# A change to a kernel

A Trainium2 kernel in Tile. Each change is traced through the code before it is run; then its result is given, and at the end why.

## The inputs

From the reference program:

~~~python
D_MODEL = 1024
BATCH = 1
SEQ = 512
DEPTH = 1
CHUNK = 64
Q_BLOCK = 128
GLA_HEADS = 4
GLA_DK = 128
GLA_DV = 256
GLA_LOWRANK = 16
GLA_GATE_TEMP = 16.0
MLA_HEADS = 8
MLA_Q_LORA = 384
MLA_KV_LORA = 256
MLA_NOPE = 128
MLA_ROPE = 64
MLA_V = 128
ROPE_THETA = 10000.0
D_FF = ((8 * D_MODEL // 3 + 255) // 256) * 256
NORM_EPS = 1e-6
IN_SPLITS = (
    GLA_HEADS * GLA_DK,
    GLA_HEADS * GLA_DK,
    GLA_HEADS * GLA_DV,
    GLA_HEADS * GLA_DV,
    GLA_LOWRANK,
    MLA_Q_LORA,
    MLA_KV_LORA,
    MLA_ROPE,
)
D_IN = sum(IN_SPLITS)
GLA_WIDTH = GLA_HEADS * GLA_DV
MLA_WIDTH = MLA_HEADS * MLA_V
HEAD_DIM = 64
N_FOX_HEADS = 8
N_SB_HEADS = 8
FOX_WIDTH = N_FOX_HEADS * HEAD_DIM
SB_WIDTH = N_SB_HEADS * HEAD_DIM
MIX_WIDTH = FOX_WIDTH + SB_WIDTH
IN_COLS = 3 * FOX_WIDTH + 3 * SB_WIDTH + N_FOX_HEADS
N_MEM = 256
N_MEM_HEADS = 4
MEM_HEAD_DIM = D_MODEL // N_MEM_HEADS
D_FF_2 = ((8 * D_MODEL // 3 + 255) // 256) * 256
CONV_WIDTH = 3
EPS = 1e-6
def setup_inputs(seed=0):
    out = dict(first_inputs(seed))
    for name, value in second_inputs(seed + 1).items():
        if name != "x":
            out[name + "_2"] = value
    return out
def setup_inputs(seed=0):
    import zlib
    import numpy as np
    out = dict(_drawn_inputs(seed))
    spreads = {}
    factors = {'gla_norm': 3.02,
     'q_norm': 8.0,
     'kv_norm': 8.0,
     'b_gate': 7.509,
     'post_mix_norm': 3.037,
     'pre_ffn_norm': 3.015,
     'post_ffn_norm': 4.167,
     'attn_norm_g_2': 4.108,
     'fox_out_g_2': 7.683,
     'sb_out_g_2': 7.824,
     'xattn_norm_g_2': 8.0,
     'mem_norm_g_2': 8.0,
     'ffn_norm_g_2': 6.653,
     'conv_b_2': 7.044,
     'final_norm_g_2': 2.789}
    for name, (base, spread) in spreads.items():
        noise = np.random.default_rng([zlib.crc32(name.encode()), seed]).standard_normal(out[name].shape)
        drawn = base * np.exp(spread * noise) if base else spread * noise
        out[name] = __import__('jax').numpy.asarray(drawn.astype(out[name].dtype))
    for name, factor in factors.items():
        out[name] = (out[name] * factor).astype(out[name].dtype)
    return out
~~~

## The kernel

This version passes the check below. Parts that the changes do not touch are left out, as marked.

~~~python
from collections import deque
from contextlib import ExitStack
import numpy as np
import concourse.bass as bass
import concourse.tile as tile
from concourse import mybir
from concourse._compat import with_exitstack
F32 = mybir.dt.float32
F32R = mybir.dt.float32r
I32 = mybir.dt.int32
AF = mybir.ActivationFunctionType
ALU = mybir.AluOpType
AX = mybir.AxisListType
P = 128
T = 512
NT = T // P
DM = 1024
KD = DM // P
FF = 2816
KF = FF // P
NMEM = 256
EPS = 1e-6
BIG = 1e30
TWO_PI = 6.283185307179586
_VECS = [
    ("pre_mix", 8), ("q_norm", 3), ("kv_norm", 2), ("b_gate", 16), ("gla_norm", 2),
    ("post_mix", 8), ("pre_ffn", 8), ("post_ffn", 8), ("attn_norm", 8), ("fox_g", 4),
    ("sb_g", 4), ("xattn", 8), ("mem_norm", 8), ("ffn_norm", 8), ("final", 8),
    ("b_forget", 1), ("conv_w0", 44), ("conv_w1", 44), ("conv_w2", 44), ("conv_b", 44),
]
VOFF = {}
_o = 0
for _n, _w in _VECS:
    VOFF[_n] = _o
    _o += _w
NV = _o
_CONSTS = [
    ("ident", 128), ("later", 128), ("incl", 128), ("strict", 128), ("nstrict", 128),
    ("ones", 128), ("chunk", 14), ("sel", 8), ("invf", 1), ("sgn", 1),
    ("mchunk", 512), ("mcausal", 512),
]
COFF = {}
_o = 0
for _n, _w in _CONSTS:
    COFF[_n] = _o
    _o += _w
NC_ = _o
@with_exitstack
def two_blocks(ctx: ExitStack, tc: tile.TileContext, d, dbg=None):
    nc = tc.nc
    V, S, G, PE = nc.vector, nc.scalar, nc.gpsimd, nc.tensor
    NSLOT, NHALF = 84, 14
    cst = ctx.enter_context(tc.tile_pool(name="cst", bufs=1))
    ar = ctx.enter_context(tc.tile_pool(name="ar", bufs=1))
    dr = ctx.enter_context(tc.tile_pool(name="dr", bufs=1, space=bass.MemoryType.DRAM))
    pp = ctx.enter_context(tc.tile_pool(name="pp", bufs=1, space=bass.MemoryType.PSUM))
    spare = deque(range(NSLOT))
    spare_half = deque(range(NHALF))
    owner = {}
    low = [NSLOT]
    def A(name, dt=F32, cols=T):
        if cols > 256 or len(spare_half) < 3:
            i = spare.popleft()
            low[0] = min(low[0], len(spare))
            ap = ar.tile([P, T], dt, tag="slot%d" % i, name=name)[:, :cols]
            owner[id(ap)] = (spare, i, ap, name)
        else:
            i = spare_half.popleft()
            ap = ar.tile([P, 256], dt, tag="half%d" % i, name=name)[:, :cols]
            owner[id(ap)] = (spare_half, i, ap, name)
        return ap
    def free(*xs):
        for x in xs:
            if isinstance(x, (tuple, list)):
                free(*x)
            else:
                home, i = owner.pop(id(x))[:2]
                home.append(i)
    def ring(pool, n, shape, name, dt=F32):
        tiles = [pool.tile(shape, dt, name="%s%d" % (name, i)) for i in range(n)]
        at = [0]
        def take():
            at[0] += 1
            return tiles[(at[0] - 1) % n]
        return take
    banks = [pp.tile([P, T], F32, name="bank%d" % i) for i in range(8)]
    rings = {}
    def share(**kw):
        for name, which in kw.items():
            rings[name] = deque(which)
    def bank(name):
        i = rings[name].popleft()
        rings[name].append(i)
        return banks[i]
    MM, AT, OP, ST = (lambda: bank("mm")), (lambda: bank("at")), (lambda: bank("op")), (lambda: bank("st"))
    share(mm=(0, 1, 2, 3, 4), at=(5, 6), op=(7,), st=(5, 6))
    RAW = ring(ar, 3, [P, 1024], "wr")
    SMALL = ring(cst, 32, [P, 8], "sm")
    RTOK = ring(cst, 16, [P, NT], "rtok")
    def small(w):
        return SMALL()[:, :w]
    def f(ap):
        return ap.bitcast(F32)
    def hi_lo(hi, lo, src, scale=None, eh=None, el=None):
        eh, el = eh or S, el or V
        if eh is G:
            r = G.tensor_scalar(hi, src, 1.0 if scale is None else scale, 0.0, ALU.mult, ALU.add)
        elif scale is None:
            r = S.copy(hi, src) if eh is S else V.tensor_copy(hi, src)
        else:
            r = S.activation(hi, src, AF.Copy, scale=scale)
        if scale is None:
            q = el.tensor_tensor(lo, src, f(hi), ALU.subtract)
        else:
            q = V.scalar_tensor_tensor(lo, src, scale, f(hi), ALU.mult, ALU.subtract)
        return r.ins, q.ins
    made, hold, hold2 = [], [], []
    share_w, turn = [0], [0]
    def pair(name, src, scale=None, cols=T, eh=None, el=None):
        hi, lo = A(name + "h", F32R, cols), A(name + "l", F32R, cols)
        made[:] = hi_lo(hi[:, :cols], lo[:, :cols], src, scale, eh, el)
        return hi, lo
    table = {"name": None, "load": None, "last": []}
    TABLES = {"exp_ln": "natural_log_exp_and_others", "exp_tanh": "exp_and_others",
              "silu": "silu_and_others", "sin": "trig_and_small"}
    def order(later, earlier):
        tc.add_manual_dep(later, earlier.name,
                          mybir.DependencyInfo(mybir.DependencyClass.NoSync, mybir.DependencyReason.DATA),
                          reason="table of functions")
    def act(name, out, in_, func, **kw):
        if table["name"] != name:
            load = S.preload_act_table_set(TABLES[name])
            for i in table["last"]:
                order(load.ins, i)
            table.update(name=name, load=load.ins, last=[])
        r = S.activation(out, in_, func, **kw)
        order(r.ins, table["load"])
        table["last"].append(r.ins)
        return r
    def wload(src):
        n = src.shape[-1]
        raw = RAW()
        nc.sync.dma_start(raw[:, :n], src)
        ws = []
        for c in range(0, n, T):
            turn[0] += 1
            ws.append(pair("w", raw[:, c:min(c + T, n)], None, min(T, n - c),
                           el=G if share_w[0] and turn[0] % share_w[0] == 0 else None))
            for later, earlier in zip(made, hold):
                order(later, earlier)
        return ws
    def wtile(w, n, kt, k0=0):
        step = 8
        ws = []
        for c0 in range(0, kt, step):
            ws.append(wload(w[n, :, (k0 + c0) * P:(k0 + min(kt, c0 + step)) * P]))
        return step, ws
    def wpart(wt, k):
        step, ws = wt
        hi, lo = ws[k // step][k % step // 4]
        s = slice(k % step % 4 * P, (k % step % 4 + 1) * P)
        return hi[:, s], lo[:, s]
    def mm3(ps, a, b, first, last):
        (ah, al), (bh, bl) = a, b
        r = PE.matmul(ps, lhsT=ah, rhs=bh, start=first, stop=False)
        PE.matmul(ps, lhsT=ah, rhs=bl, start=False, stop=False)
        PE.matmul(ps, lhsT=al, rhs=bh, start=False, stop=last)
        return r.ins
    def lin(w, n, hs, cols=T, k0=0, after=None):
        kt = len(hs)
        ps = MM()
        wt = wtile(w, n, kt, k0)
        for k in range(kt):
            r = mm3(ps[:, :cols], wpart(wt, k), hs[k], k == 0, k == kt - 1)
            if k == 0 and after:
                order(r, after)
        free(wt[1])
        return ps
    def lin_group(w, ns, hs, wts=None):
        kt = len(hs)
        pss = [MM() for _ in ns]
        wts = wts or [wtile(w, n, kt) for n in ns]
        for k in range(kt):
            for ps, wt in zip(pss, wts):
                mm3(ps, wpart(wt, k), hs[k], k == 0, k == kt - 1)
        free([wt[1] for wt in wts])
        return pss
    def lin_tok(w, b, hs, nt=NT):
        pss = [MM() for _ in range(nt)]
        for k0 in range(0, len(hs), 2):
            ws = wload(w[b, :, k0 * T:(k0 + 2) * T])
            for k in (k0, k0 + 1):
                for t in range(nt):
                    tok_step(pss[t], hs[k], t, ws[k - k0], k == 0, k == len(hs) - 1)
            free(ws)
        return pss
    def tok_step(ps, h, t, w, first, last):
        q = slice(t * P, (t + 1) * P)
        return mm3(ps, (h[0][:, q], h[1][:, q]), w, first, last)
    HALVES = (slice(0, 256), slice(256, 512))
    def seven_sums(b0, b1):
        h0, h1 = HALVES
        u, v = A("t12"), A("t34")
        V.tensor_tensor(u[:, h0], b0[:, h1], b0[:, h0], ALU.subtract)
        V.tensor_tensor(u[:, h1], b1[:, h1], u[:, h0], ALU.subtract)
        V.tensor_tensor(v[:, h0], b1[:, h1], b0[:, h1], ALU.subtract)
        V.tensor_tensor(v[:, h1], b1[:, h0], u[:, h1], ALU.subtract)
        return repair(u), repair(v)
    def seven(w, na, nb, hs, ts, out):
# ... lines 210 to 218 left out
        a21, a22 = [o[:, :n_] for o in own]
        def cols(p, c):
            return p[0][:, c], p[1][:, c]
        def ps_for(a, b):
            ps = MM()
            for k in range(half):
                mm3(ps[:, :256], (a[0][:, k * P:(k + 1) * P], a[1][:, k * P:(k + 1) * P]), b(k),
                    k == 0, k == half - 1)
            free(a)
            return ps[:, :256]
        def plus(ps, x):
            o = A("u", F32, 256)
            V.tensor_tensor(o[:, :256], ps, x[:, :256], ALU.add)
            return o
        def summed(x, y, op):
            o = A("s", F32, n_)
            V.tensor_tensor(o[:, :n_], x, y, op)
            return o
# ... lines 237 to 261 left out
        free(own)
        out(nb, ps_for(w7, lambda k: cols(ts[k][1], h1)), u3[:, :256], h0)
        free(u3)
    def rsqrt(y, src, scale):
        v = small(y.shape[1])
        V.tensor_scalar(v, src, scale, EPS, ALU.mult, ALU.add)
        G.tensor_tensor(y, v, minus_half[:, :y.shape[1]], ALU.pow)
    class Stat:
        def __init__(self, n, cols=T, esq=None, eadd=None, late=False):
            self.n, self.cols, self.acc, self.late, self.wait = n, cols, {}, late, {}
            self.esq, self.eadd = esq or S, eadd or V
            self.R, self.r = None, RTOK()
            self.sums, self.turns = {}, {}
        def add(self, src, c=None):
            c = c or slice(0, self.cols)
            w = c.stop - c.start
            q = A("sq", F32, w)
            if self.esq is S:
                i = S.activation(q[:, :w], src, AF.Square)
                if hold2:
                    order(i.ins, hold2[0])
            else:
                self.esq.tensor_tensor(q[:, :w], src, src, ALU.mult)
            if self.late:
                q, self.wait[c.start] = self.wait.get(c.start), q
            if q is None:
                return
            if c.start not in self.acc:
                self.acc[c.start] = q
            else:
                acc = self.acc[c.start][:, :w]
                i = self.eadd.tensor_tensor(acc, acc, q[:, :w], ALU.add)
                if hold2:
                    order(i.ins, hold2[1])
                free(q)
        def done(self, c=None, direct=False):
            c = c or slice(0, self.cols)
            w = c.stop - c.start
            t0, nt = c.start // P, w // P
            acc = [self.acc.pop(c.start)] + ([self.wait.pop(c.start)] if self.late else [])
            ps = ST()
            for t in range(nt):
                for q in acc:
                    i = PE.matmul(ps[:, 2 * t:2 * t + 2], lhsT=q[:, t * P:(t + 1) * P], rhs=C("ones")[:, 0:2],
                                  start=q is acc[0], stop=q is acc[-1])
            self.sums[c.start] = i.ins
            free(acc)
            r = self.r[:, t0:t0 + nt]
            rsqrt(r, ps[:, 0:2 * nt:2], 1.0 / self.n)
            pb = ST()
            for t in range(nt):
                i = PE.transpose(pb[:, t * P:(t + 1) * P], r[:, t:t + 1].broadcast_to([P, P]), C("ident"))
            self.turns[c.start] = i.ins
            if direct:
                return pb[:, :w]
            if self.R is None:
                self.R = A("R")
            S.copy(self.R[:, c], pb[:, :w])
            return self.R, self.r
    vec = cst.tile([P, NV], F32, name="vec")
    nc.scalar.dma_start(vec[:, 0:8], d["vec"][:, 0:8])
    nc.scalar.dma_start(vec[:, 8:], d["vec"][:, 8:])
    zero = cst.tile([P, P], F32, name="zero")
    V.memset(zero, 0.0)
    for i in range(8):
        PE.matmul(banks[7][:, 0:P], lhsT=zero, rhs=zero, start=True, stop=True)
    xs = [A("x") for k in range(KD)]
    w01 = [RAW() for n in range(2)]
    def load_x(ks, xs):
        for k in ks:
            nc.sync.dma_start(xs[k], d["xT"][k])
    def load_w01(c):
        for n in range(2):
            nc.sync.dma_start(w01[n][:, c], d["w1T"][n, :, c])
    PARTS = (slice(0, 256), slice(256, 512), slice(512, 1024))
    for i, ks in enumerate(((0,), (1,), (2, 3), (4, 5, 6, 7))):
        load_x(ks, xs)
        if i < 3:
            load_w01(PARTS[i])
    con = cst.tile([P, NC_], F32, name="con")
    nc.sync.dma_start(con, d["con"])
    minus_half = cst.tile([P, 8], F32, name="minus_half")
    V.memset(minus_half, -0.5)
    one = cst.tile([P, 1], F32, name="one")
    V.memset(one, 1.0)
    def C(name):
        i = COFF[name]
        return con[:, i:i + dict(_CONSTS)[name]]
    def vcol(name, i=0, n=1):
        return vec[:, VOFF[name] + i:VOFF[name] + i + n]
    half_bg = cst.tile([P, 16], F32, name="half_bg")
    V.tensor_scalar(half_bg, vcol("b_gate", 0, 16), 0.5, None, ALU.mult)
    half_gn = cst.tile([P, 2], F32, name="half_gn")
    V.tensor_scalar(half_gn, vcol("gla_norm", 0, 2), 0.5, None, ALU.mult)
    def const_r(name):
        c = C(name)
        o = cst.tile([P, c.shape[1]], F32R, name=name + "_r")
        V.tensor_copy(o, c)
        return o
    later_r, incl_r, ones_r = const_r("later"), const_r("incl"), const_r("ones")
    ident_r, nstrict_r, sel_r = const_r("ident"), const_r("nstrict"), const_r("sel")
    chunk_r = const_r("chunk")
    def normed(src_tiles, gain, n, before=None, **kw):
        st = Stat(n, **kw)
        hs = []
        for k, x in enumerate(src_tiles):
            if before:
                before(k)
            hs.append(pair("h", x, vcol(gain, k)))
        for x in src_tiles:
            st.add(x)
        return hs, st
    def evac(ps, name, Rt, scale=None, cols=T):
        o = A(name)
        if scale is None:
            V.tensor_tensor(o[:, :cols], ps[:, :cols], Rt[:, :cols], ALU.mult)
        else:
            V.scalar_tensor_tensor(o[:, :cols], ps[:, :cols], scale, Rt[:, :cols], ALU.mult, ALU.mult)
        return o
    def repair(x, cols=T, eh=None, el=None):
        p = pair("pr", x[:, :cols], None, cols, eh, el)
        free(x)
        return p
    def last_halves(ns, wts, hs, out, after=None, stat=None, at=(0, 0)):
        marks = []
        for c in HALVES:
            step = 0
            for n, wt in zip(ns, wts):
                ps = MM()
                for k, (hh, hl) in enumerate(hs):
                    r = mm3(ps[:, :256], wpart(wt, k), (hh[:, c], hl[:, c]), k == 0, k == len(hs) - 1)
                    for m, earlier in marks:
                        if step == m or step > m and k == 0:
                            order(r, earlier)
                    step += 1
                out(n, ps[:, :256], c)
            if after:
                after(c)
                if stat and c.start == 0:
                    marks = [(at[0], stat.sums[0]), (at[1], stat.turns[0])]
        free([wt[1] for wt in wts])
    def first_halves(at, ns, wts, hs, st, out, before=None, tok=None, tok_out=None):
        for i, c in enumerate(HALVES):
            st.done(c)
            ts = range(2 * i, 2 * i + 2) if tok else ()
            tps = [MM() for t in ts]
            pss = [MM() for n in ns]
            last = len(hs) - 1
            def after(r, step):
                for m, earlier in marks:
                    if m == step:
                        order(r, earlier)
            def tok_k(k, step):
                for t, ps in zip(ts, tps):
                    after(tok_step(ps, hs[k], t, tok[k], k == 0, k == last), step)
            def lin_k(k, j, step):
                hh, hl = hs[k]
                after(mm3(pss[j][:, :256], wpart(wts[j], k), (hh[:, c], hl[:, c]), k == 0, k == last), step)
            if i == 0:
                marks = [(at[0], st.sums[0]), (at[1], st.turns[0])]
                if before:
                    marks.append((at[2], before.turns[256]))
                for k in range(len(hs)):
                    tok_k(k, k)
                    for j in range(len(ns)):
                        lin_k(k, j, k)
            else:
                marks = [(at[3], st.sums[256]), (at[4], st.turns[256])]
                for k in range(len(hs)):
                    tok_k(k, k - len(hs))
                for j in range(len(ns)):
                    for k in range(len(hs)):
                        lin_k(k, j, j if k == 0 else None)
            for t, ps in zip(ts, tps):
                tok_out(t, ps)
            for j, n in enumerate(ns):
                out(n, pss[j][:, :256], c)
        free([wt[1] for wt in wts])
        free(tok or [])
    def chained(src, gain, n, step=None):
        hs = [(A("hh", F32R), A("hl", F32R)) for _ in src]
        st = Stat(n, esq=S, eadd=G)
        for c in HALVES:
            steps, los = [], []
            for k, x in enumerate(src):
                steps.append(step(k, c) if step else [])
                hold[:] = hi_lo(hs[k][0][:, c], hs[k][1][:, c], x[:, c], vcol(gain, k))
                los.append(hold[1])
                st.add(x[:, c], c)
            if step:
                line = []
                for k in range(KD + 2):
                    line += steps[k] if k < KD else []
                    line += [los[k - 2]] if k > 1 else []
                for later, earlier in zip(line[1:], line):
                    order(later, earlier)
        return hs, st
# ... lines 459 to 469 left out
        c2 = float(np.float32(round((TWO_PI - c1) * 2 ** 19) / 2 ** 19))
# ... lines 471 to 484 left out
        sel = A("sel")
# ... lines 486 to 501 left out
    def rope(x, rows=P):
        rot = A("rot")
        for b in range(0, rows, 64):
            S.copy(rot[b:b + 32], x[b + 32:b + 64])
            S.copy(rot[b + 32:b + 64], x[b:b + 32])
        G.tensor_tensor(rot[:rows], rot[:rows], sinT[:rows], ALU.mult)
        V.tensor_tensor(x[:rows], x[:rows], cosT[:rows], ALU.mult)
        V.tensor_tensor(x[:rows], x[:rows], rot[:rows], ALU.add)
        free(rot)
# ... lines 511 to 553 left out
    for t in range(NT):
# ... lines 555 to 557 left out
        PE.matmul(dp, lhsT=later_r, rhs=nh, start=True, stop=False)
        PE.matmul(dp, lhsT=later_r, rhs=nlo, start=False, stop=True)
        E_ = A("E")
# ... lines 561 to 566 left out
    dec = cst.tile([P, 32], F32, name="dec")
# ... lines 568 to 570 left out
    for hd in range(4):
# ... lines 572 to 581 left out
    share(mm=(0, 1, 2, 3), at=(4, 5, 6, 7), op=())
# ... lines 583 to 588 left out
    def gla_inputs(hf):
        vs = [pair("v", ps, rt[:, t:t + 1]) for t, ps in enumerate(lin_tok(d["w1K"], 1 + hf, hs))]
        qs = [repair(evac(lin(d["w1T"], 6 + hd, hs), "q", R, 128 ** -0.5)) for hd in (2 * hf, 2 * hf + 1)]
        return vs, qs
# ... lines 593 to 667 left out
    def gate(n):
        z = evac(lin(d["w_gate"], n, hs), "gate", R)
        act("exp_tanh", z, z, AF.Tanh, scale=0.5, bias=half_bg[:, n:n + 1])
        return z
    share(mm=(0, 1, 2, 3), at=(4, 5, 6), op=(7,), st=(4, 5, 6))
    away = []
    for n in range(KD):
        g = gate(KD + n)
        o = dr.tile([P, T], F32, name="away%d" % n)
# ... lines 677 to 680 left out
    def softmax(ps, w, mask):
        s, p = A("sc", F32, w), A("p", F32, w)
        mn, su = small(1), small(1)
        V.tensor_tensor_reduce(s[:, :w], ps[:, :w], mask, 1.0, BIG, ALU.add, ALU.min, mn)
        act(table_exp[0], p[:, :w], s[:, :w], AF.Exp, bias=mn, scale=-1.0, accum_out=su)
        free(s)
        V.reciprocal(su, su)
        if table_exp[0] == "exp_tanh":
            V.tensor_scalar(p[:, :w], p[:, :w], su, None, ALU.mult)
        else:
            S.activation(p[:, :w], p[:, :w], AF.Copy, scale=su)
        return p
    def transposed(ps_tiles, b):
        tp = AT()
        for i in range(b, NT):
            PE.transpose(tp[:, i * P:(i + 1) * P], ps_tiles[i][:, b * P:(b + 1) * P], C("ident"))
        return pair("pt", tp[:, b * P:], cols=T - b * P)
# ... lines 698 to 711 left out
    def place(o, rows, src, a):
        nc.sync.dma_start(f(o[rows]), f(src[a]))
    HALF = (slice(0, 64), slice(64, 128))
    def stacked(p, hh):
        o = A("stk", F32R)
        for rows, src in zip(HALF, p):
            place(o, rows, src, HALF[hh])
        return o
    def mla_pair(hp):
        x = evac(lin(d["w_uq"], 8 + hp, cqs), "qpe", Rq, mscale)
        rope(x)
        xp = repair(x)
        Q2 = [stacked(xp, hh) for hh in range(2)]
        free(xp)
        vb = []
        for t, ps in enumerate(lin_tok_half(d["w_ukvV"], hp // 2, ckvs, hp % 2)):
            v = A("v", F32R)
            hi_lo(v[:, 0:256], v[:, 256:512], ps[:, 0:256], rkv[:, t:t + 1])
            vb.append(v)
        return Q2, vb
    def mla_qk(hd):
        qn = repair(evac(lin(d["w_uq"], hd, cqs), "qn", Rq, mscale))
        kn = repair(evac(lin(d["w_ukvK"], hd, ckvs), "kn", Rkv))
        return qn, kn
    def mla_scores(Q2, qn, kn):
        pt = []
        for i in range(NT):
            w = (i + 1) * P
            q = slice(i * P, (i + 1) * P)
            ps = AT()
            mm3(ps[:, :w], (qn[0][:, q], qn[1][:, q]), (kn[0][:, :w], kn[1][:, :w]), True, False)
            PE.matmul(ps[:, :w], lhsT=Q2[:, q], rhs=K2a[:, :w], start=False, stop=False)
            PE.matmul(ps[:, :w], lhsT=Q2[:, q], rhs=K2b[:, :w], start=False, stop=True)
            pt.append(softmax(ps, w, C("mchunk")[:, T - w:]))
        free(Q2, qn, kn)
        return pt
    def mla_values(pt, vb, hh):
        op = OP()
        for b in range(NT):
            ph, pl = transposed(pt, b)
            free(pt[b])
            sl = slice(b * P, T)
            mm3(op[:, sl], (vb[b][:, hh * P:(hh + 1) * P], vb[b][:, 256 + hh * P:256 + (hh + 1) * P]),
                (ph[:, :T - b * P], pl[:, :T - b * P]), b == 0, b == NT - 1)
            free(ph, pl)
        if hh == 1:
            free(vb)
        return pair("om", op)
# ... lines 760 to 762 left out
    Rq, _ = stq.done()
# ... lines 764 to 775 left out
    def mix_a(n):
        ps = lin(d["w_o_gla"], n, ogs)
        V.scalar_tensor_tensor(mix[n], mix[n], 1.0, ps, ALU.add, ALU.mult)
    oms = []
    last = None
    for hd in range(8):
# ... lines 782 to 785 left out
        last = cur
# ... lines 787 to 820 left out
    def post_norm(fs, st, gain, xs):
        def step(k, c):
            r = V.scalar_tensor_tensor(fs[k][:, c], fs[k][:, c], vcol(gain, k), st.R[:, c], ALU.mult, ALU.mult)
            q = (G if k % 2 else V).tensor_tensor(xs[k][:, c], xs[k][:, c], fs[k][:, c], ALU.add)
            if c.stop == T:
                free(fs[k])
                if k == KD - 1:
                    free(st.R)
            return [r.ins] if k % 2 else [r.ins, q.ins]
        return step
# ... lines 831 to 834 left out
    def mixed_out(n, ps, c):
        st.add(ps, c)
        S.copy(fs[n][:, c], ps)
    def both(out):
        def whole(n, ps):
            for c in HALVES:
                out(n, ps[:, c], c)
        return whole
# ... lines 843 to 846 left out
    share(mm=(0, 1, 2, 3, 4, 5), at=(6, 7), op=(), st=(6, 7))
# ... lines 848 to 850 left out
    HF = KF // 2
    firsts = {}
    def first_out(n, ps, c):
        if c.start == 0:
            firsts[n] = A("z")
        V.tensor_tensor(firsts[n][:, c], ps, sth.R[:, c], ALU.mult)
    first_halves((6, 7, 3, 2, 4), range(6), ws, hs, sth, first_out, st)
    R = sth.R
    fs = [None] * KD
    hid = []
    def fs_first(n, ps):
        fs[n] = A("f")
        S.copy(fs[n], ps)
    st = Stat(DM)
    def fs_add(n, ps, c):
        V.tensor_tensor(fs[n][:, c], fs[n][:, c], ps, ALU.add)
        st.add(fs[n][:, c], c)
    def gated(zg, zu):
        act("silu", zg, zg, AF.Silu)
        V.tensor_tensor(zu, zu, zg, ALU.mult)
        free(zg)
        hid.append(repair(zu))
# ... lines 873 to 878 left out
    def normed_sums(k, gain, R):
        b = []
        for j in (k, k + KD // 2):
            x = A("n")
            V.scalar_tensor_tensor(x, xs[j], vcol(gain, j), R, ALU.mult, ALU.mult)
            ns[j] = pair("n", x)
            b.append(x)
        ts.append(seven_sums(*b))
        free(b)
# ... lines 888 to 895 left out
    def seven_pair(w, na, nb):
        o = {na: A("z"), nb: A("z")}
        def out(n, ps, u, c):
            V.tensor_tensor(o[n][:, c], ps, u, ALU.add)
        seven(w, na, nb, ns, ts, out)
        return o[na], o[nb]
    share(mm=range(8), at=(), op=(), st=())
# ... lines 903 to 920 left out
    share(mm=(0, 1, 2, 3, 4, 5), at=(6, 7), op=(), st=(6, 7))
    def down_last(w, hid, out, after, ahead=None, nl=2, stat=None, at=(0, 0)):
        k0 = KF - len(hid)
        for n in range(KD - nl):
            both(out)(n, lin(w, n, hid, k0=k0))
        wl2 = [wtile(w, n, KF - k0, k0) for n in range(KD - nl, KD)]
        if ahead:
            ahead()
        last_halves(range(KD - nl, KD), wl2, hid, out, after, stat, at)
        free(hid)
    v2ws, qkws = [], []
    def ahead():
        for k in range(0, KD, 2):
            v2ws.extend(wload(d["w2V"][0, :, k * T:(k + 2) * T]))
        qkws.extend(wtile(d["w2T"], n, KD) for n in (0, 4))
    down_last(d["w_fd"], hid, fs_add, st.done, ahead, 3, st, (5, 14))
    hs, sth = chained(xs, "attn_norm", DM, post_norm(fs, st, "post_ffn", xs))
    def value_tile(t, ps):
        row = []
        for hf in range(2):
            v2 = A("v2", F32R)
            vv = v2.rearrange("p (h s x) -> p h s x", h=4, s=2)
            src = ps[:, hf * 256:(hf + 1) * 256].rearrange("p (h x) -> p h x", h=4)
            S.activation(vv[:, :, 0, :], src, AF.Copy, scale=sth.r[:, t:t + 1])
            V.scalar_tensor_tensor(vv[:, :, 1, :], src, sth.r[:, t:t + 1], f(vv[:, :, 0, :]),
                                   ALU.mult, ALU.subtract)
            row.append(v2)
        return row
    mk = []
    mv = [[None, None], [None, None]]
    def memory_values(b):
        for t, ps in enumerate(lin_tok(d["w_mv"], b, memk, 2)):
            mv[t][b] = pair("mv", ps, rm[:, t:t + 1])
    def memory_keys(n, after=None):
        x = evac(lin(d["w_mk"], n, memk, NMEM, 0, after), "mk", Rm, None, NMEM)
        if n % 2 == 0:
            mk.append((A("mkh", F32R), A("mkl", F32R)))
        cs = slice((n % 2) * NMEM, (n % 2 + 1) * NMEM)
        hi_lo(mk[-1][0][:, cs], mk[-1][1][:, cs], x[:, :NMEM])
        free(x)
    fvals = []
    firsts = {}
    def first_qk(n, ps, c):
        if c.start == 0:
            firsts[n] = A("fq")
        if n == 0:
            V.scalar_tensor_tensor(firsts[n][:, c], ps, -0.125, sth.R[:, c], ALU.mult, ALU.mult)
        else:
            V.tensor_tensor(firsts[n][:, c], ps, sth.R[:, c], ALU.mult)
    first_halves((7, 7, 5, 0, 1), (0, 4), qkws, hs, sth, first_qk, st, v2ws, lambda t, ps: fvals.append(value_tile(t, ps)))
    share(mm=(0, 1, 2, 3), at=(4, 5, 6), op=(7,), st=(4, 5, 6))
    R = sth.R
    table_exp[0] = "exp_ln"
# ... lines 974 to 981 left out
    for k in range(KD):
        for part in range(2):
            PE.matmul(ps[0:40], lhsT=wfr[:, 40 * k:40 * k + 40], rhs=hs[k][part],
                      start=k + part == 0, stop=k + part == KD)
    zf, ef = A("zf"), A("ef")
    S.copy(ef[0:8], ps[32:40])
# ... lines 988 to 1001 left out
    def doubled(p, hh):
        out = []
        for src in p:
            o = A("dbl", F32R)
            for rows in HALF:
                place(o, rows, src, HALF[hh])
            out.append(o)
        return out
    def pv2_step(op, vals, hd, b, pr):
        cols = slice((hd % 4) * P, (hd % 4 + 1) * P)
        sl = slice(b * P, T)
        v2 = vals[b][hd // 4][:, cols]
        PE.matmul(op[:, sl], lhsT=v2, rhs=pr[0][:, :T - b * P], start=(b == 0), stop=False)
        r = PE.matmul(op[:, sl], lhsT=v2, rhs=pr[1][:, :T - b * P], start=False, stop=(b == NT - 1))
        return r.ins
    def pv2_out(op, hd, o):
        tmp = A("tmp")
        S.copy(tmp[0:64], op[64:128])
        hh = hd % 2
        V.tensor_tensor(o[64 * hh:64 * hh + 64], op[0:64], tmp[0:64], ALU.add)
        free(tmp)
    def sb_keep(q2, kst, b):
        w = T - b * P
        sl = slice(b * P, T)
        dg = slice(b * P, (b + 1) * P)
        z = AT()
        PE.matmul(z[:, :w], lhsT=kst[:, dg], rhs=q2[0][:, sl], start=True, stop=False)
        PE.matmul(z[:, :w], lhsT=kst[:, dg], rhs=q2[1][:, sl], start=False, stop=False)
        PE.matmul(z[:, :P], lhsT=ident_r, rhs=nstrict_r, start=False, stop=True)
        e = A("e", F32, w)
        S.activation(e[:, :w], z[:, :w], AF.Abs)
        act("exp_ln", e[:, :w], e[:, :w], AF.Exp, scale=-1.0)
        act("exp_ln", e[:, :w], e[:, :w], AF.Ln, bias=one)
        V.scalar_tensor_tensor(e[:, :w], z[:, :w], 0.0, e[:, :w], ALU.max, ALU.add)
        lh, ll = A("lkh", F32R, w), A("lkl", F32R, w)
        V.tensor_scalar(lh[:, :w], e[:, :w], -1.0, None, ALU.mult)
        V.scalar_tensor_tensor(ll[:, :w], e[:, :w], -1.0, f(lh[:, :w]), ALU.mult, ALU.subtract)
        free(e)
        return lh, ll
    def sb_values(hd, lks, q2, kst, op, b):
        w = T - b * P
        sl = slice(b * P, T)
        dg = slice(b * P, (b + 1) * P)
        z = AT()
        PE.matmul(z[:, :w], lhsT=kst[:, dg], rhs=q2[0][:, sl], start=True, stop=False)
        PE.matmul(z[:, :w], lhsT=kst[:, dg], rhs=q2[1][:, sl], start=False, stop=False)
        for b2 in range(b, NT):
            lt = incl_r if b2 == b else ones_r
            for part in lks[b2]:
                PE.matmul(z[:, (b2 - b) * P:w], lhsT=lt, rhs=part[:, :T - b2 * P], start=False, stop=False)
        PE.matmul(z[:, :P], lhsT=ident_r, rhs=nstrict_r, start=False, stop=True)
        free(lks[b])
        a = A("aw", F32, w)
        act("exp_ln", a[:, :w], z[:, :w], AF.Exp)
        ah, al = A("ah", F32R, w), A("al", F32R, w)
        hi_lo(ah[:, :w], al[:, :w], a[:, :w])
        free(a)
        r = pv2_step(op, svals, hd, b, (ah, al))
        free(ah, al)
        return r
    def fox_scores(hd, qst, k2):
        pt = []
        for i in range(NT):
            w = (i + 1) * P
            q = slice(i * P, (i + 1) * P)
            ps = AT()
            PE.matmul(ps[:, :w], lhsT=qst[:, q], rhs=k2[0][:, :w], start=True, stop=False)
            PE.matmul(ps[:, :w], lhsT=qst[:, q], rhs=k2[1][:, :w], start=False, stop=False)
            PE.matmul(ps[:, :w], lhsT=sel_r[:, hd:hd + 1].broadcast_to([P, P]), rhs=cf[:, :w],
                      start=False, stop=True)
            pt.append(softmax(ps, w, C("mcausal")[:, T - w:]))
        free(qst, k2)
        return pt
    def fox_values(hd, pt, o):
        op = OP()
        for b in range(NT):
            pr = transposed(pt, b)
            free(pt[b])
            pv2_step(op, fvals, hd, b, pr)
            free(pr)
        pv2_out(op, hd, o)
    def fox_inputs(hp):
        if hp:
            xq = evac(lin(d["w2T"], hp, hs), "fq", R, -0.125)
            xk = evac(lin(d["w2T"], 4 + hp, hs), "fk", R)
        else:
            xq, xk = firsts[0], firsts[4]
        pq, pk = repair(xq), repair(xk)
        out = [(stacked(pq, hh), doubled(pk, hh)) for hh in range(2)]
        free(pq, pk)
        return out
    def sb_raw(hp):
        xq = evac(lin(d["w2T"], 8 + hp, hs), "sq", R, 0.125)
        xk = evac(lin(d["w2T"], 12 + hp, hs), "sk", R)
        return xq, xk
    def sb_inputs(xq, xk):
        pq, pk = repair(xq), repair(xk)
        out = [(doubled(pq, hh), stacked(pk, hh)) for hh in range(2)]
        free(pq, pk)
        return out
    def half_out(os_, off, Ro, ns):
        for n in ns:
            y = evac(lin(d["w_out2"], n, os_, k0=off), "y", Ro)
            V.tensor_tensor(xs[n], xs[n], y, ALU.add)
            free(y)
    fo, so = [], []
    stf, sts = Stat(512, esq=S, eadd=V), Stat(512, esq=S, eadd=V)
    def closing(os_, st, gain):
        def close(hd, o):
            if hd % 2 == 1:
                st.add(o)
                os_.append(pair("bo", o, vcol(gain, hd // 2)))
                free(o)
        return close
    close = closing(fo, stf, "fox_g")
    fin = [fox_inputs(0)]
    sraw = []
    last, o = None, None
    for hd in range(8):
        if hd == 1:
            memk, Rm, rm = memory()
        pt = fox_scores(hd, *fin[hd // 2][hd % 2])
        if last:
            fox_values(*last)
            close(last[0], last[2])
        if hd % 2 == 0:
            o = A("fo")
            if hd < 6:
                fin.append(fox_inputs(hd // 2 + 1))
            else:
                svals = [value_tile(t, ps) for t, ps in enumerate(lin_tok(d["w2V"], 1, hs))]
        else:
            sraw.append(sb_raw(hd // 2))
        last = (hd, pt, o)
    free(hs, R)
    share(mm=(0, 1, 2), at=(3, 4, 5, 6), op=(7,))
    sin_ = [sb_inputs(*sraw[0])]
    fox_values(*last)
    close(last[0], last[2])
    free(fvals, cf)
    Rf, _ = stf.done()
    close = closing(so, sts, "sb_g")
    fill = [x.split() for x in ('y0 y1 k0 y2|y3 y4|k1 k2|y5 y6 y7 k3|k4 k5||v0 v1||k6 k7').split("|")]
    def between(what, after=None):
        for w in what:
            kind, n = w[0], int(w[1])
            if kind == "y":
                half_out(fo, 0, Rf, [n])
                if n == KD - 1:
                    free(fo, Rf)
            elif kind == "k":
                memory_keys(n, after)
            else:
                memory_values(n)
    last, o = None, None
    for hd in range(9):
        lks = []
        if last:
            op = OP()
        if hd < 8:
            q2, kst = sin_[hd // 2][hd % 2]
        for b in range(NT):
            if hd < 8:
                lks.append(sb_keep(q2, kst, b))
            if last:
                end = sb_values(*last[:4], op, b)
        if last:
            pv2_out(op, last[0], last[4])
            close(last[0], last[4])
            free(last[2:4])
        if hd == 8:
            break
        if hd % 2 == 0:
            o = A("so")
        if hd % 2 == 0 and hd < 6:
            sin_.append(sb_inputs(*sraw[hd // 2 + 1]))
        last = (hd, lks, q2, kst, o)
        between(fill[hd])
    between(fill[8], end)
    free(svals)
    share(mm=(0, 1, 2, 3), at=(4, 5, 6), op=(7,), st=(4, 5, 6))
    free(memk, Rm)
    share_w[0] = 0
    Rs, _ = sts.done()
    half_out(so, 4, Rs, range(4))
    def so_out(n, ps, c):
        y = A("y", F32, 256)
        V.tensor_tensor(y[:, :256], ps, Rs[:, c], ALU.mult)
        V.tensor_tensor(xs[n][:, c], xs[n][:, c], y[:, :256], ALU.add)
        free(y)
    wl4 = [wtile(d["w_out2"], n, 4, 4) for n in range(4, 8)]
    ws = [wtile(d["w_mq"], n, KD) for n in range(6)]
    share(mm=(0, 1, 2, 3, 4, 5), at=(6, 7), op=(), st=(6, 7))
    last_halves(range(4, 8), wl4, so, so_out)
    free(so, Rs)
    hs, sth = chained(xs, "xattn", DM)
    firstq = []
    def first_q(n, ps, c):
        if c.start == 0:
            firstq.append(A("mq"))
        V.scalar_tensor_tensor(firstq[n][:, c], ps, -0.0625, sth.R[:, c], ALU.mult, ALU.mult)
    first_halves((5, 7, None, 2, 3), range(6), ws, hs, sth, first_q)
    R = sth.R
    def cross_scores(h, qs):
        pt = []
        for i in range(NT):
            q = slice(i * P, (i + 1) * P)
            ps = AT()
            for j in range(2):
                cs = slice(j * NMEM, (j + 1) * NMEM)
# ... lines 1212 to 1218 left out
            V.tensor_scalar(p[:, :NMEM], p[:, :NMEM], su, None, ALU.mult)
            pt.append(p)
        free(qs)
        return h, pt
    def cross_values(h, pt):
        ptt = []
        for b in range(2):
            tp = AT()
            for i in range(NT):
                PE.transpose(tp[:, i * P:(i + 1) * P], pt[i][:, b * P:(b + 1) * P], C("ident"))
            ptt.append(pair("pt", tp))
        free(pt)
        out = []
        for j in range(2):
            op = AT()
            c0 = (h % 2) * 256 + j * P
            for b in range(2):
# ... lines 1236 to 1240 left out
    mo = []
    share(mm=(0, 1, 2, 3), at=(4, 5, 6, 7), st=(4, 5, 6, 7))
    q0 = [repair(q, eh=V) for q in firstq[:4]]
    c0 = cross_scores(0, q0[0:2])
# ... lines 1245 to 1248 left out
    mo += cross_values(*c0)
    c2 = cross_scores(2, q1[0:2])
    mo += cross_values(*c1)
    c3 = cross_scores(3, q1[2:4])
    mo += cross_values(*c2)
    mo += cross_values(*c3)
    free(mk, mv)
    def x_add_half(n, ps, c):
        V.tensor_tensor(xs[n][:, c], xs[n][:, c], ps, ALU.add)
    for n, ps in enumerate(lin_group(d["w_mo"], list(range(4)), mo)):
        V.tensor_tensor(xs[n], xs[n], ps, ALU.add)
    wl4 = [wtile(d["w_mo"], n, KD) for n in range(4, 8)]
    ws = [wtile(d["w_up"], n, KD) for n in range(6)]
    share(mm=(0, 1, 2, 3, 4, 5), at=(6, 7), op=(), st=(6, 7))
    last_halves(range(4, 8), wl4, mo, x_add_half)
    free(mo)
# ... lines 1265 to 1267 left out
    R = sth.R
    hid = []
    st = Stat(DM, late=True)
    def x_add(n, ps, c):
        V.tensor_tensor(xs[n][:, c], xs[n][:, c], ps, ALU.add)
        st.add(xs[n][:, c], c)
# ... lines 1274 to 1287 left out
    def down(k0, before=None):
        for i, m in enumerate((0, 4, 1, 5, 2, 6, 3, 7)):
            if before and i % 2 == 0:
                before(m)
            ps = lin(d["w_dn"], m, hid, k0=k0)
            V.tensor_tensor(xs[m], xs[m], ps, ALU.add)
        free(hid)
        hid.clear()
    def copied(ps):
        o = A("u")
        S.copy(o, ps)
        return o
# ... lines 1300 to 1308 left out
    free(R)
    share(mm=range(8), at=(), op=(), st=())
    for i, n in enumerate(range(G1, KF, 2)):
        if i % 4 < 3:
            gs = seven_pair(d["w_up"], 2 * n, 2 * n + 2)
# ... lines 1314 to 1320 left out
    free(ns, ts)
    share(mm=(0, 1, 2, 3, 4, 5), at=(6, 7), op=(), st=(6, 7))
    def final(c):
        for n in range(KD):
            S.activation(xs[n][:, c], xs[n][:, c], AF.Copy, scale=vcol("final", n))
        Rb = st.done(c, True)
        if c.start == 0:
            R = A("R")
            S.copy(R[:, c], Rb)
            Rb = R[:, c]
        for n in range(0, KD, 2):
# ... lines 1332 to 1336 left out
            free(o)
    down_last(d["w_dn"], hid, x_add, final, nl=4, stat=st, at=(5, 15))
    return low[0]
def _nt(w):
    k, n = w.shape
    return np.ascontiguousarray(w.reshape(k // P, P, n // P, P).transpose(2, 1, 0, 3).reshape(n // P, P, k))
def _tok(w):
    k, n = w.shape
    return np.ascontiguousarray(
        w.reshape(k // P, P, n // T, T).transpose(2, 1, 0, 3).reshape(n // T, P, (k // P) * T))
def _inter(a, b):
    return np.ascontiguousarray(np.stack([_nt(a), _nt(b)], 1).reshape(-1, P, a.shape[0]))
def _cols(v):
    return v.reshape(-1, P).T
_INVF = [float.fromhex(s) for s in (
    "0x1.0000000000000p+0 0x1.7ff2220000000p-1 0x1.1feb340000000p-1 0x1.afd1360000000p-2 "
    "0x1.43d1360000000p-2 0x1.e5a8460000000p-3 0x1.6c310e0000000p-3 0x1.111aee0000000p-3 "
    "0x1.99999a0000000p-4 0x1.33281a0000000p-4 0x1.ccab840000000p-5 0x1.59742a0000000p-5 "
    "0x1.030dc60000000p-5 0x1.84869e0000000p-6 0x1.235a720000000p-6 0x1.b4f7e40000000p-7 "
    "0x1.47ae140000000p-7 0x1.eb73600000000p-8 0x1.7089380000000p-8 0x1.145cee0000000p-8 "
    "0x1.9e7c700000000p-9 0x1.36d21a0000000p-9 0x1.d22a500000000p-10 0x1.5d931c0000000p-10 "
    "0x1.0624de0000000p-10 0x1.8929180000000p-11 0x1.26d42c0000000p-11 0x1.ba2e4a0000000p-12 "
    "0x1.4b96c00000000p-12 0x1.f1502a0000000p-13 0x1.74eea60000000p-13 0x1.17a8e40000000p-13").split()]
def _constants():
    i = np.arange(P)
    a, b = i[:, None], i[None, :]
    c = {}
    c["ident"] = a == b
    c["later"] = (a // 64 == b // 64) & (a > b)
    c["incl"] = a >= b
    c["strict"] = b > a
    c["nstrict"] = np.where(b > a, 0.0, -BIG)
    c["ones"] = np.ones((P, P))
    c["chunk"] = a // 64 + 6 == np.arange(14)[None, :]
    c["sel"] = (a < 64) & (a % 32 == np.arange(8)[None, :])
    c["invf"] = np.array(_INVF, np.float32)[i % 32][:, None]
    c["sgn"] = np.where(a % 64 < 32, -1.0, 1.0)
    z = np.zeros((P, T - P))
    c["mchunk"] = np.concatenate([z, np.where(b // 64 <= a // 64, 0.0, BIG)], 1)
    c["mcausal"] = np.concatenate([z, np.where(b <= a, 0.0, BIG)], 1)
    return np.concatenate([np.asarray(c[n], np.float32) for n, _ in _CONSTS], 1)
def prepare(i):
    f32 = np.float32
    i = {k: np.asarray(v) for k, v in i.items()}
    o = {}
    o["xT"] = np.ascontiguousarray(i["x"][0].T.reshape(KD, P, T))
    o["memT"] = np.ascontiguousarray(
        i["mem_2"][0].T.reshape(4, 2, P, NMEM).transpose(0, 2, 1, 3).reshape(4, P, 2 * NMEM))
    o["pos"] = np.ascontiguousarray(i["positions"].reshape(T).astype(np.int32))
    w = i["w_in"][0]
    zero = np.zeros((DM, 48), f32)
    o["w1T"] = _nt(np.concatenate(
        [w[:, 3728:3792], w[:, 3072:3088], zero, w[:, 3088:3472], w[:, 3472:3728], w[:, 0:512], w[:, 2048:3072]], 1))
# ... lines 1390 to 1431 left out
def kernel(**inputs):
    import concourse.bacc as _bacc
    from concourse.bass_utils import run_bass_kernel_spmd as _run
    arrays = prepare(inputs)
    nc = _bacc.Bacc("TRN2", target_bir_lowering=False, num_devices=1)
    aps = {n: nc.dram_tensor(n, a.shape, mybir.dt.from_np(a.dtype), kind="ExternalInput").ap()
           for n, a in arrays.items()}
    aps["outT"] = nc.dram_tensor("outT", (KD, P, T), F32, kind="ExternalOutput").ap()
    with tile.TileContext(nc, schedule_with_timeline_sim=True) as tc:
        two_blocks(tc, aps)
    r = _run(nc, [arrays], core_ids=[0])
# ... lines 1443 to 1445 left out
~~~

## The check

Each version is built for the chip and then run in the instruction-level simulator with its race detector on. The run must end, and the outputs must be finite and agree with the reference within bounds. A version can fail by a data race, a semaphore race, a deadlock, NaN or inf, wrong values, a read of memory that it has not written, or a refusal by the build. The simulator fills memory that was never written with NaN and refuses most reads of bytes that still belong to an earlier tile. Tile gives a tile its slot at its first write; tiles of one tag take their slots in the order in which the code first writes them, while other ready work may be reordered; a deadlock over slots is found when the kernel is built.

## Change 1, to the kernel above

~~~diff
--- before.py
+++ after.py
@@ -35,7 +35,7 @@
     _o += _w
 NV = _o
 _CONSTS = [
-    ("ident", 128), ("later", 128), ("incl", 128), ("strict", 128), ("nstrict", 128),
+    ("ident", 128), ("later", 128), ("incl", 128), ("strict", 128), ("nstrict", 256),
     ("ones", 128), ("chunk", 14), ("sel", 8), ("invf", 1), ("sgn", 1),
     ("mchunk", 512), ("mcausal", 512),
 ]
@@ -1020,14 +1020,21 @@
         hh = hd % 2
         V.tensor_tensor(o[64 * hh:64 * hh + 64], op[0:64], tmp[0:64], ALU.add)
         free(tmp)
-    def sb_keep(q2, kst, b):
-        w = T - b * P
-        sl = slice(b * P, T)
-        dg = slice(b * P, (b + 1) * P)
+    PARTS = (((0, 0),), ((3, 0), (1, P)), ((2, 0),))
+    def sb_scores(q2, kst, part):
         z = AT()
-        PE.matmul(z[:, :w], lhsT=kst[:, dg], rhs=q2[0][:, sl], start=True, stop=False)
-        PE.matmul(z[:, :w], lhsT=kst[:, dg], rhs=q2[1][:, sl], start=False, stop=False)
-        PE.matmul(z[:, :P], lhsT=ident_r, rhs=nstrict_r, start=False, stop=True)
+        for j in range(2):
+            for b, c in part:
+                w = T - b * P
+                PE.matmul(z[:, c:c + w], lhsT=kst[:, b * P:(b + 1) * P], rhs=q2[j][:, b * P:],
+                          start=(j == 0), stop=False)
+        return z, sum(T - b * P for b, _ in part)
+    def masked(z, part):
+        w = len(part) * P
+        PE.matmul(z[:, :w], lhsT=ident_r, rhs=nstrict_r[:, :w], start=False, stop=True)
+    def sb_keep(q2, kst, part):
+        z, w = sb_scores(q2, kst, part)
+        masked(z, part)
         e = A("e", F32, w)
         S.activation(e[:, :w], z[:, :w], AF.Abs)
         act("exp_ln", e[:, :w], e[:, :w], AF.Exp, scale=-1.0)
@@ -1038,27 +1045,31 @@
         V.scalar_tensor_tensor(ll[:, :w], e[:, :w], -1.0, f(lh[:, :w]), ALU.mult, ALU.subtract)
         free(e)
         return lh, ll
-    def sb_values(hd, lks, q2, kst, op, b):
-        w = T - b * P
-        sl = slice(b * P, T)
-        dg = slice(b * P, (b + 1) * P)
-        z = AT()
-        PE.matmul(z[:, :w], lhsT=kst[:, dg], rhs=q2[0][:, sl], start=True, stop=False)
-        PE.matmul(z[:, :w], lhsT=kst[:, dg], rhs=q2[1][:, sl], start=False, stop=False)
-        for b2 in range(b, NT):
-            lt = incl_r if b2 == b else ones_r
-            for part in lks[b2]:
-                PE.matmul(z[:, (b2 - b) * P:w], lhsT=lt, rhs=part[:, :T - b2 * P], start=False, stop=False)
-        PE.matmul(z[:, :P], lhsT=ident_r, rhs=nstrict_r, start=False, stop=True)
-        free(lks[b])
+    def sb_values(hd, lks, q2, kst, op, k):
+        part = PARTS[k]
+        at = {b: (m, c) for m, pt in enumerate(PARTS) for b, c in pt}
+        z, w = sb_scores(q2, kst, part)
+        for x in lks[k]:
+            PE.matmul(z[:, :w], lhsT=incl_r, rhs=x[:, :w], start=False, stop=False)
+        for b, c in part:
+            for b2 in range(b + 1, NT):
+                m, c2 = at[b2]
+                for x in lks[m]:
+                    PE.matmul(z[:, c + (b2 - b) * P:c + T - b * P], lhsT=ones_r, rhs=x[:, c2:c2 + T - b2 * P],
+                              start=False, stop=False)
+        masked(z, part)
         a = A("aw", F32, w)
         act("exp_ln", a[:, :w], z[:, :w], AF.Exp)
         ah, al = A("ah", F32R, w), A("al", F32R, w)
         hi_lo(ah[:, :w], al[:, :w], a[:, :w])
         free(a)
-        r = pv2_step(op, svals, hd, b, (ah, al))
+        cols = slice((hd % 4) * P, (hd % 4 + 1) * P)
+        for b, c in part:
+            for x in (ah, al):
+                r = PE.matmul(op[:, b * P:], lhsT=svals[b][hd // 4][:, cols], rhs=x[:, c:c + T - b * P],
+                              start=(b == 0 and x is ah), stop=(b == 2 and x is al))
         free(ah, al)
-        return r
+        return r.ins
     def fox_scores(hd, qst, k2):
         pt = []
         for i in range(NT):
@@ -1134,7 +1145,7 @@
             sraw.append(sb_raw(hd // 2))
         last = (hd, pt, o)
     free(hs, R)
-    share(mm=(0, 1, 2), at=(3, 4, 5, 6), op=(7,))
+    share(mm=(0, 1, 2), at=(3, 4, 5), op=(6, 7))
     sin_ = [sb_inputs(*sraw[0])]
     fox_values(*last)
     close(last[0], last[2])
@@ -1160,12 +1171,13 @@
             op = OP()
         if hd < 8:
             q2, kst = sin_[hd // 2][hd % 2]
-        for b in range(NT):
+        for k, part in enumerate(PARTS):
             if hd < 8:
-                lks.append(sb_keep(q2, kst, b))
+                lks.append(sb_keep(q2, kst, part))
             if last:
-                end = sb_values(*last[:4], op, b)
+                end = sb_values(*last[:4], op, k)
         if last:
+            free(*last[1])
             pv2_out(op, last[0], last[4])
             close(last[0], last[4])
             free(last[2:4])
@@ -1365,7 +1377,7 @@
     c["later"] = (a // 64 == b // 64) & (a > b)
     c["incl"] = a >= b
     c["strict"] = b > a
-    c["nstrict"] = np.where(b > a, 0.0, -BIG)
+    c["nstrict"] = np.tile(np.where(b > a, 0.0, -BIG), (1, 2))
     c["ones"] = np.ones((P, P))
     c["chunk"] = a // 64 + 6 == np.arange(14)[None, :]
     c["sel"] = (a < 64) & (a % 32 == np.arange(8)[None, :])
~~~

### Trace

1. The diff, hunk by hunk.
 - `_CONSTS`: `nstrict` goes from 128 to 256 columns, so `con` and `nstrict_r` each grow 512 bytes per partition and later `COFF` offsets shift.
 - `sb_keep` becomes `PARTS`, `sb_scores`, `masked` and `sb_keep(q2, kst, part)`. One AT bank now holds blocks 3 and 1 together.
 - `sb_values` takes part index `k`, reads `lks` by part, accumulates into `op` itself, and no longer frees `lks[b]`.
 - `share(mm=(0, 1, 2), at=(3, 4, 5), op=(6, 7))`: bank 6 moves from AT to OP.
 - The head loop iterates over `PARTS`, and `free(*last[1])` is added.
 - `_constants`: `nstrict` is tiled twice.

2. Constants. `np.tile(..., (1, 2))` gives [128, 256], matching the declared 256. `NC_` is computed from `_CONSTS` and `con` is sized by it, while `const_r` takes its width from `c.shape[1]`, so `nstrict_r` is [P, 256] and fully written. Table and array agree.

3. Space. Printed `ar` tiles: 84 × 2048 + 14 × 1024 + 3 × 4096 = 198656 bytes per partition. Printed `cst` tiles before the change, raw: `sm` 1024, `rtok` 256, `vec` 1120, `zero` 512, `con` 7264, `minus_half` 32, `one` 4, `half_bg` 64, `half_gn` 8, five 512-byte `_r` tiles 2560, `sel_r` 32, `chunk_r` 56, `dec` 128. That is 13060, so 211716 in all, and 212740 after the added 1024. With 32-byte padding the sums are 212032 and 213056. The Trainium skill's SBUF page gives about 208 KiB usable, 212992 if exact. The raw sum fits by 252 bytes and the padded one exceeds by 64. The limit is stated approximately and some lines are left out, so a build refusal is a real possibility that the printed lines do not settle.

4. The name `PARTS`. It already exists as three slices, used in `load_w01(PARTS[i])`. That loop finishes before the rebinding, and `load_w01` receives its slice as an argument. No printed later use expects slices.

5. Geometry of a part. Part 0 is b=0, c=0, w=512. Part 1 is b=3 at columns 0:128 and b=1 at 128:512, total 128 + 384 = 512, one full bank. Part 2 is b=2, w=256. `masked` on part 1 writes z[:, 0:256] with two copies of `nstrict`. Columns 0:128 are block 3's diagonal and 128:256 are block 1's, so the mask lands correctly.

6. Does the accumulation in `sb_scores` hold on part 1? The line is `start=(j == 0), stop=False`, inside `for j` and then `for b, c in part`. The four matmuls in queue order on one bank are:
 - j=0, b=3: z[:, 0:128], start=True. Bits of the bank are cleared, columns 0:128 are written with kst·q2[0], and their bits are set.
 - j=0, b=1: z[:, 128:512], start=True.
 - j=1, b=3: z[:, 0:128], start=False.
 - j=1, b=1: z[:, 128:512], start=False.
 The Trainium skill's PSUM page states that a `first_mm` matmul clears the written bits over the whole 2 KiB bank in the quadrants it writes, whichever bytes it covers, and leaves data alone. It also states that a matmul without the flag overwrites where the bit is clear. So the second start clears the bits of columns 0:128. The third matmul then finds them clear and overwrites the q2[0] product with the q2[1] product.

7. Is anything between them able to save the first product? No other matmul on the bank intervenes, TensorE matmuls complete in program order, and the j=0 product of block 3 is not recomputed. The other columns are sound: for b=1 the bits are set by its own start, so j=1 adds. Parts 0 and 2 have one start each and are sound.

8. What the loss means. `doubled(pq, hh)` yields q2[0] from the hi part of `repair` and q2[1] from the lo part, the rounding residue. Block 3's z therefore holds only the residue product, near zero, with the mask then added correctly because the third matmul set the bits. `sb_keep` takes Abs, Exp and Ln of it: finite, about ln 2 for every unmasked entry regardless of the score. These feed `lks[1]` columns 0:128, used for block 3 itself and, through `ones_r`, as a term for blocks 0, 1 and 2 at queries 384 to 511. `sb_values` calls `sb_scores` again and repeats the loss. So for all eight heads the last 127 of 512 queries get wrong weights. No NaN arises, since z is written before every read.

9. Is `op` subject to the same fault? There the flag is `start=(b == 0 and x is ah)`, and part 0 comes first and covers all 512 columns. Parts (3, 1) and 2 then add with bits set. The last stop is b=2 with `al`, the final matmul issued. This one accumulates correctly.

10. Cross terms. For b=0, b2 = 1, 2, 3 read `lks[1]` at 128, `lks[2]` at 0 and `lks[1]` at 0, with widths 384, 256 and 128 into z[:, 128:], z[:, 256:] and z[:, 384:]. For b=1 at c=128, b2=2 gives z[:, 256:512] and b2=3 gives z[:, 384:512]. For b=3 the range is empty. `last[1]` holds three complete pairs by then, so all reads are of written tiles.

11. Lifetimes and banks. `lks` pairs are now held until `free(*last[1])`, after the last matmul is traced, and released once each. Whether `spare` ever runs empty cannot be formed from the printed lines. ST still names banks 4, 5 and 6 during `stf.done()`, overlapping OP's bank 6, but these are accesses to the same tile and Tile orders them. `end` is `r.ins`, as `between(fill[8], end)` expects.

12. Weighing. On a chip the overwritten hi product in step 6 is certain on every schedule and yields finite, plainly wrong results for about a quarter of the queries in the second attention half. The build's space limit could be met earlier, but that rests on an approximate limit and a padding detail. The forecast is finite output that disagrees with the reference.

Verdict before the run: it gives wrong values (chance of passing: 4 in 100).

### Result

The version was refused by the build.

~~~text
ValueError: Not enough space for pool "ar" with 194 kb per partition, max_allocated=0 in MemoryType.SB. There was 193.78125 kb per partition left
  Pool allocated at kernel.py:54
  line 1453, in kernel: two_blocks(tc, aps)
~~~

## Trying a fix

Step 3 raised this risk: pool "ar" needs 194 kb (198656 bytes) and 193.78125 kb (198432) remained, 224 short; the change added 1024. Doubling only `nstrict_r` saves 512 in `con` and keeps the single mask matmul. Step 6's second start is also mended: only `c == 0` starts.

~~~diff
--- before.py
+++ after.py
@@ -36,5 +36,5 @@
 NV = _o
 _CONSTS = [
-    ("ident", 128), ("later", 128), ("incl", 128), ("strict", 128), ("nstrict", 256),
+    ("ident", 128), ("later", 128), ("incl", 128), ("strict", 128), ("nstrict", 128),
     ("ones", 128), ("chunk", 14), ("sel", 8), ("invf", 1), ("sgn", 1),
     ("mchunk", 512), ("mcausal", 512),
@@ -360,5 +360,8 @@
         return o
     later_r, incl_r, ones_r = const_r("later"), const_r("incl"), const_r("ones")
-    ident_r, nstrict_r, sel_r = const_r("ident"), const_r("nstrict"), const_r("sel")
+    ident_r, sel_r = const_r("ident"), const_r("sel")
+    nstrict_r = cst.tile([P, 2 * P], F32R, name="nstrict_r")
+    for c in (0, P):
+        V.tensor_copy(nstrict_r[:, c:c + P], C("nstrict"))
     chunk_r = const_r("chunk")
     def normed(src_tiles, gain, n, before=None, **kw):
@@ -1028,5 +1031,5 @@
                 w = T - b * P
                 PE.matmul(z[:, c:c + w], lhsT=kst[:, b * P:(b + 1) * P], rhs=q2[j][:, b * P:],
-                          start=(j == 0), stop=False)
+                          start=(j == 0 and c == 0), stop=False)
         return z, sum(T - b * P for b, _ in part)
     def masked(z, part):
@@ -1378,5 +1381,5 @@
     c["incl"] = a >= b
     c["strict"] = b > a
-    c["nstrict"] = np.tile(np.where(b > a, 0.0, -BIG), (1, 2))
+    c["nstrict"] = np.where(b > a, 0.0, -BIG)
     c["ones"] = np.ones((P, P))
     c["chunk"] = a // 64 + 6 == np.arange(14)[None, :]
~~~

Pool "ar" should fit with 288 bytes to spare, since 512 returned bytes exceed the 224 missing. In part 1 only block 3 starts the bank; block 1 then finds clear bits, overwrites its own columns, and both q2[1] products add. The remaining risk is that `lks` pairs live longer, so `spare` could run empty at a place where left-out lines hold slots; a rough count of the printed holders stays below 84. A pass is likely. Chance of passing: 85 in 100.

The patched version passed the check.

The pass confirms that the pool now fits and the patched version's values agree; it was not run on a chip. The patch cures the shortage by shrinking `con`, and keeps the paired blocks and the single mask matmul. It gives up only the doubled host table. `start=(j == 0 and c == 0)` was not tested alone, so the run does not prove that it was needed. The forecast's rough count of slots covered only the printed holders; slots held by left-out lines were not in it.

## Why change 1 failed

The deciding rule comes from the message: all SBUF pools share one per-partition budget, and `ar` must fit in what the pools before it leave. Before the change 800 bytes were spare, which protected these lines. A constant kept both in `con` and as an `_r` tile is paid for twice, and the 1024 added bytes exceeded that margin.

On a chip. The build refuses this version, so no program exists and nothing reaches a chip.

The trace in hindsight. Step 12 went wrong, not for want of the sum but in ranking it. Step 3 reached 212740 bytes raw and 213056 padded, against 212992, then left the refusal as one that "the printed lines do not settle". SBUF tiles are padded to 32 bytes per partition, so the raw sum that fits by 252 bytes should have been dropped. The padded sum of printed tiles alone exceeds 208 KiB by 64 bytes, and unprinted tiles could only add to it. A build refusal also precedes any value. The shortage is 160 bytes more than step 3's 64.

Steps 6 to 8 describe a second fault, the two `start=(j == 0)` matmuls in one bank. It rests on the Trainium skill's bank-wide clearing of written bits, and no run showed it, because the refusal came first. The patched version does not have it: in `sb_scores` each bank is started once.

To carry over. When a change widens a tile in a kernel whose SBUF is nearly full, count every copy of its data (here `nstrict` in `con` and in `nstrict_r`) with tiles padded to 32 bytes, and let a padded sum over the limit outrank any fault that needs a run.
